# A change to a kernel

A Trainium2 kernel in Tile. Each change is traced through the code before it is run; then its result is given, and at the end why.

## The inputs

From the reference program:

~~~python
D_MODEL = 1024
BATCH = 1
SEQ = 1024
DEPTH = 1
CTX_LEN = 256
GRID_W = 64
D_MIX = 1024
HEAD_DIM = 64
N_Q_HEADS = 8
N_KV_HEADS = 2
Q_PER_KV = N_Q_HEADS // N_KV_HEADS
D_ATTN = N_Q_HEADS * HEAD_DIM
D_KV = N_KV_HEADS * HEAD_DIM
N_GM_GROUPS = 8
GM_GROUP_DIM = 64
D_GM = N_GM_GROUPS * GM_GROUP_DIM
CHUNK = 128
Q_BLOCK = 128
D_IN = D_ATTN + 2 * D_KV + 2 * D_GM
ROPE_THETA = 10000.0
N_EXPERTS = 16
CAPACITY_FACTOR = 2
EXPERT_FF = 2048
EPS = 1e-6
kernel_name = "hybrid_gqa_gmlp_ecmoe_dit_layer"
_drawn_inputs = setup_inputs
def setup_inputs(seed: int = 0) -> dict:
    key = jax.random.key(seed)
    ks = jax.random.split(key, 21)
    f32 = jnp.float32
    L = DEPTH
    def nrm(k, shape, s):
        return jax.random.normal(k, shape, f32) * s
    return {
        "x": nrm(ks[0], (BATCH, SEQ, D_MODEL), 1.0),
        "c": nrm(ks[1], (BATCH, D_MODEL), 1.0),
        "ctx": nrm(ks[2], (BATCH, CTX_LEN, D_MODEL), 1.0),
        "c_ctx": nrm(ks[3], (D_MODEL,), 1.0),
        "w_mod": nrm(ks[4], (L, D_MODEL, 6 * D_MODEL), D_MODEL ** -0.5),
        "b_mod": nrm(ks[5], (L, 6 * D_MODEL), 0.02),
        "g_mix": 1.0 + nrm(ks[6], (L, D_MODEL), 0.02),
        "g_ffn": 1.0 + nrm(ks[7], (L, D_MODEL), 0.02),
        "w_in": nrm(ks[8], (L, D_MODEL, D_IN), D_MODEL ** -0.5),
        "q_gain": 1.0 + nrm(ks[9], (L, HEAD_DIM), 0.02),
        "k_gain": 1.0 + nrm(ks[10], (L, HEAD_DIM), 0.02),
        "v_gain": 1.0 + nrm(ks[11], (L, D_GM), 0.02),
        "w_s": nrm(ks[12], (L, N_GM_GROUPS, CHUNK, CHUNK), CHUNK ** -0.5),
        "b_s": 1.0 + nrm(ks[13], (L, N_GM_GROUPS, CHUNK), 0.02),
        "w_out": nrm(ks[14], (L, D_MIX, D_MODEL), D_MIX ** -0.5),
        "w_router": nrm(ks[15], (L, D_MODEL, N_EXPERTS), D_MODEL ** -0.5),
        "w1": nrm(ks[16], (L, N_EXPERTS, D_MODEL, EXPERT_FF), D_MODEL ** -0.5),
        "w3": nrm(ks[17], (L, N_EXPERTS, D_MODEL, EXPERT_FF), D_MODEL ** -0.5),
        "w2": nrm(ks[18], (L, N_EXPERTS, EXPERT_FF, D_MODEL), EXPERT_FF ** -0.5),
        "g_final": 1.0 + nrm(ks[19], (D_MODEL,), 0.02),
    }
def setup_inputs(seed=0):
    import zlib
    import numpy as np
    out = dict(_drawn_inputs(seed))
    spreads = {}
    factors = {'ctx': 4.481,
     'g_mix': 2.947,
     'g_ffn': 2.778,
     'q_gain': 8.0,
     'k_gain': 8.0,
     'v_gain': 4.111,
     'b_s': 3.405,
     'g_final': 2.832}
    for name, (base, spread) in spreads.items():
        noise = np.random.default_rng([zlib.crc32(name.encode()), seed]).standard_normal(out[name].shape)
        drawn = base * np.exp(spread * noise) if base else spread * noise
        out[name] = __import__('jax').numpy.asarray(drawn.astype(out[name].dtype))
    for name, factor in factors.items():
        out[name] = (out[name] * factor).astype(out[name].dtype)
    return out
~~~

## The kernel

This version passes the check below. Parts that the changes do not touch are left out, as marked.

~~~python
from contextlib import ExitStack
from itertools import chain, cycle
import concourse.bass as bass
import concourse.tile as tile
from concourse import mybir
from concourse._compat import with_exitstack
F32 = mybir.dt.float32
F32R = mybir.dt.float32r
BF = mybir.dt.bfloat16
I32 = mybir.dt.int32
AF = mybir.ActivationFunctionType
OP = mybir.AluOpType
AX = mybir.AxisListType
PSUM = bass.MemoryType.PSUM
P = 128
D = 1024
S = 1024
CTX = 256
NT = S // P
NC = CTX // P
NK = NT + NC
DJ = D // P
HD = 64
NQ = 8
NKV = 2
QPK = NQ // NKV
NE = 16
CAP = 128
# ... lines 29 to 37 left out
def layer(ctx: ExitStack, tc: tile.TileContext, a, out, dbg=None):
    nc = tc.nc
    dbg = dbg or {}
    def pool(name, bufs=1, side=None, **kw):
        return tc.alloc_tile_pool(name=name, bufs=bufs, side=side, reuse_waits="tile", **kw)
# ... lines 43 to 45 left out
    rawp = pool("rawp", 2, side="right")
    whl = pool("whl", 6, side="right")
    def w_pair():
        return [[whl.tile([P, 2, 512], F32R, name=n) for n in ("whi", "wlo")] for _ in range(2)]
    def w_part(pair, jj):
        return [w[:, jj % 2, :] for w in pair[jj // 2]]
    ident = consts.tile([P, P], F32, name="ident")
    nc.gpsimd.memset(ident, 1.0)
    nc.gpsimd.affine_select(out=ident, in_=ident, compare_op=OP.is_equal, fill=0.0, base=0,
                            pattern=[[-1, P]], channel_multiplier=1)
    sel4 = consts.tile([4, 2], F32, name="sel4")
    nc.vector.tensor_add(sel4, ident[:4, 0:2], ident[:4, 2:4])
# ... lines 58 to 62 left out
    def rsqrt_mean(dst, ss, n, w):
        nc.vector.tensor_scalar(dst, ss, 1.0 / n, EPS, op0=OP.mult, op1=OP.add)
        nc.gpsimd.tensor_tensor(dst, dst, mhalf[:, :w], op=OP.pow)
# ... lines 66 to 70 left out
    modl = consts.tile([P, 32], F32, name="modl")
    B1, B2 = modc[:, 0:8, :], modl[:, 8:16]
    G1 = consts.tile([P, DJ, 2], F32, name="G1")
    G2 = consts.tile([P, DJ], F32, name="G2")
    wr = consts.tile([P, DJ, NE], F32, name="wr")
    brow = consts.tile([P, NE], F32, name="brow")
    affs32 = consts.tile([P, NT + 1, NE], F32, name="affs")
    affs = affs32[:, :NT]
    nc.gpsimd.memset(affs32[:, NT:], 0.0)
    gate = consts.tile([P, NE], F32, name="gate")
    idx = consts.tile([P, NE], I32, name="idx")
    mixp = pool("mixp")
    HA = [mixp.tile([P, 2, DJ, P], F32R, name=f"H{i}") for i in range(2)]
    gms = pool("gms")
    def gm_tiles(dt):
        return [gms.tile([P, 2048], dt, name=f"gm{i}") for i in range(2)]
    kvp = pool("kvp")
# ... lines 88 to 94 stand in the diff
        return [kvp.tile([P, 4, DJ, P], dt, name=n) for n in ("HL1", "HH1")]
    def h_part(w, t):
        return (HA[t // 2][:, t % 2] if t < 4 else HH1[:, t - 4]) if w == 0 else HL[t // 4][:, t % 4]
    psA = pool("psA", 1, space=PSUM)
    xs = pool("xs", 1, side="right")
    mS = tc.manual_schedule()
    mS.__enter__()
    vecs = xs.tile([NV, P], F32, name="vecs")
    nc.scalar.activation(csil[:, 0, 0:1], onec, AF.Silu)
    for r0, n, src in ((0, 8, "c"), (8, 8, "c_ctx")):
        nc.sync.dma_start(vecs[r0:r0 + n], a[src].rearrange("(r p) -> r p", p=P))
    pv = psA.tile([P, 512], F32, name="tp", bufs=3)
    nc.tensor.transpose(pv[:, :16], vecs[:16], ident[:16, :16])
    nc.scalar.activation(csil.rearrange("p j i -> p i j"), pv[:, :16].rearrange("p (i j) -> p i j", i=2), AF.Silu)
    nc.vector.tensor_copy(c4[:, :, 0:2], csil)
    nc.vector.tensor_sub(c4[:, :, 2:4], csil, c4[:, :, 0:2].bitcast(F32))
    def split_to(hi, lo, src, eng=None):
        nc.scalar.copy(hi, src)
        (eng or nc.vector).tensor_tensor(lo, src, hi.bitcast(F32), op=OP.subtract)
    XS = {}
    gm4 = gm_tiles(F32)
    def x_load(kt):
        XS[kt] = gm4[kt // 2 - 2][:, kt % 2 * D:(kt % 2 + 1) * D] if 4 <= kt < 8 else xs.tile(
            [P, D], F32, name="x", bufs=4)
        nc.sync.dma_start(XS[kt], a["x"][kt * P:(kt + 1) * P, :] if kt < NT else
                          a["ctx"][(kt - NT) * P:(kt - NT + 1) * P, :])
    def x_prep(kt):
        x = XS[kt]
# ... lines 123 to 126 left out
        yield
        nc.vector.tensor_scalar(x, x, r, None, op0=OP.mult)
        yield
    def x_steps(kts):
        gs = [x_prep(kt) for kt in kts]
        next(gs[0])
        for g, g2 in zip(gs, gs[1:] + [iter(())]):
            next(g2, None)
            yield
            next(g)
            yield
    LOW_P = ((2, 4, 6), (), ())
    def modulate(g, n, j):
        i = 1 if g == 2 else 0
        pt = psA.tile([P, 512], F32, name="tp", bufs=3)[:, :n * P]
        for t in range(n):
            nc.tensor.transpose(pt[:, t * P:(t + 1) * P], XS[g * 4 + t][:, j * P:(j + 1) * P], ident)
        h = xs.tile([P, 512], F32, name="h", bufs=2)[:, :n * P]
        pv, hv = (w.rearrange("p (t c) -> p t c", t=n) for w in (pt, h))
        parts = [(slice(0, 2), HA[0]), (slice(2, 4), HA[1])] if g == 0 else [(slice(0, n), HH1 if g == 1 else HHC[0])]
        nc.scalar.activation(h, pt, AF.Identity, scale=G1[:, j, i:i + 1], bias=B1[:, j, i:i + 1])
        for t, hi in parts:
            nc.vector.tensor_copy(hi[:, :, j, :], hv[:, t])
        for t, hi in parts:
            (nc.gpsimd if j in LOW_P[g] else nc.vector).tensor_tensor(HL[g][:, t, j, :], hv[:, t], hi[:, :, j, :].bitcast(F32),
                                                                      op=OP.subtract)
    def kv_group(g, side, steps):
        n = 2 if g == 2 else 4
        ps = [psA.tile([P, 512], F32, name="pj", bufs=4) for _ in range(n)]
        if g == 0:
            modulate(g, n, 0)
            modulate(g, n, 1)
            split_to(*wkv2, rkv[:, 2:4, :])
        for j in range(DJ):
# ... lines 161 to 168 left out
            for t in range(n):
                hh = (HHC[0][:, t] if g == 2 else h_part(0, g * 4 + t))[:, j, :]
                hl = HL[g][:, t, j, :]
                nc.tensor.matmul(ps[t][:, :256], hh, wkv[j // 4][0][:, j % 4, :], start=(j == 0), stop=False)
                nc.tensor.matmul(ps[t][:, :256], hh, wkv[j // 4][1][:, j % 4, :], start=False, stop=False)
                nc.tensor.matmul(ps[t][:, :256], hl, wkv[j // 4][0][:, j % 4, :], start=False, stop=(j == DJ - 1))
            for _ in range(steps[j]):
                next(side, None)
        for t in range(n):
            kt = g * 4 + t
            nc.scalar.copy(kraw[:, kt], ps[t][:, :128].rearrange("p (g d) -> p g d", g=NKV))
            nc.scalar.copy(V[:, kt * NKV:(kt + 1) * NKV], ps[t][:, 128:256].rearrange("p (g d) -> p g d", g=NKV))
    pm1 = psA.tile([P, 512], F32, name="pk", bufs=1)[:, :32].rearrange("p (b i) -> p b i", i=2)
    wraw = [rawp.tile([P, 4, 512], F32, name="raw") for _ in range(2)]
# ... lines 183 to 185 left out
    wraw += [rawp.tile([P, 4, 512], F32, name="raw") for _ in range(2)]
# ... lines 187 to 189 left out
    def mod_rows(n):
        jh = n % 2
        if jh == 0:
            XS["pr"] = psA.tile([P, 512], F32, name="pj", bufs=4)
        pr = XS["pr"]
        pair = w_pair()
        if n < 7:
            for h in range(2):
                split_to(*pair[h], wraw[n][:, h * 2:h * 2 + 2, :])
        for jj in range(4):
            j = jh * 4 + jj
            wh, wl = w_part(pair, jj)
            if n == 7:
                split_to(wh, wl, wraw[n][:, jj, :])
            nc.tensor.matmul(pr[:4, :], c4[:, j, :], wh, start=(j == 0), stop=False)
            nc.tensor.matmul(pr[:4, :], c4[:, j, :], wl, start=False, stop=(j == DJ - 1))
    def mod_columns(n, pr):
        mr = xs.tile([P, 512], F32, name="h", bufs=2)[:4]
        nc.vector.tensor_copy(mr, pr[:4, :])
# ... lines 209 to 216 left out
    for kt in range(4):
        x_load(kt)
    pr = None
    for n in range(8):
        mod_rows(n)
        if n == 2:
            pv = psA.tile([P, 512], F32, name="tp", bufs=3)
            nc.tensor.transpose(pv[:, :NV], vecs, ident[:NV, :NV])
            nc.vector.tensor_copy(colv, pv[:, :NV])
            gmixc, gffnc, bmodc, bsc, gfc = (colv[:, i:j] for i, j in ((16, 24), (24, 32), (32, 80), (80, 88), (88, 96)))
        if n % 2 == 0 and n:
            mod_columns(n // 2 - 1, pr)
        pr = XS["pr"]
        if n == 3:
# ... lines 231 to 234 left out
            for kt in range(4, 8):
                x_load(kt)
    wkv = w_pair()
    xst = x_steps(range(4))
    next(xst)
    mod_columns(3, pr)
    for _ in range(2):
# ... lines 242 to 245 left out
    for _ in xst:
# ... lines 247 to 249 left out
    wraw = [rawp.tile([P, 4, 512], F32, name="raw") for _ in range(2)]
# ... lines 251 to 266 left out
    for kt in (8, 9):
# ... lines 268 to 270 left out
    HHC = []
# ... lines 272 to 286 left out
    def at(s, k, f, *args):
        plan.setdefault((s, k), []).append((f, args))
    wst = [wb, [None, None], [None, None]]
    wrest = rawp.tile([P, 4, 512], F32, name="raw")
# ... lines 291 to 299 left out
        for jj in range(4):
# ... lines 301 to 304 left out
    wg = rawp.tile([P, 4, 512], F32, name="raw")
    gs = {}
    def g_load(n):
        if n < 64:
            cb, j = divmod(n, DJ)
            nc.sync.dma_start(wg[:, n % 4, :], a["w_mod"][j * P:(j + 1) * P, 2048 + cb * 512:2560 + cb * 512])
    def g_unit(n):
        cb, j = divmod(n, DJ)
# ... lines 313 to 320 left out
        if j == 2 and cb:
            gs["pm"] = psA.tile([P, 512], F32, name="pk", bufs=1)
            for b_ in range(4):
                nc.tensor.matmul(gs["pm"][:, b_:b_ + 1], gs[cb - 1][:, b_ * P:(b_ + 1) * P], onec, start=True, stop=True)
        if j == 4 and cb:
            c = (cb - 1) * 4
            nc.vector.tensor_tensor(modl[:, c:c + 4], gs["pm"][:, :4], bmodc[:, 16 + c:20 + c], op=OP.add)
# ... lines 328 to 338 left out
    def k_norm(step):
        kv = kraw.rearrange("p t g d -> p (t g) d")
        if step == 0:
            ks["big"] = pq_.tile([P, NK, NKV, HD], F32, name="big")
            ks["ss"] = pq_.tile([P, NK * NKV], F32, name="kss")
            nc.scalar.activation(ks["big"], kraw, AF.Square)
        big, ss = ks["big"], ks["ss"]
        if step == 1:
            nc.vector.tensor_reduce(out=ss, in_=big.rearrange("p t g d -> p (t g) d"), axis=AX.X, op=OP.add)
            rsqrt_mean(ss, ss, HD, NK * NKV)
        if step == 2:
            nc.vector.tensor_tensor(kv, kv, ss.unsqueeze(2).to_broadcast([P, NK * NKV, HD]), op=OP.mult)
        if step == 3:
            nc.vector.tensor_tensor(kv, kv, kgb[:, None, :].to_broadcast([P, NK * NKV, HD]), op=OP.mult)
        if step == 4:
            ks["kr"] = pq_.tile([P, NT, NKV * 2, 32], F32, name="kr")
        tk = big.rearrange("p t g d -> p (t g d)")[:, :NT * 128].rearrange("p (t g s i) -> p t g s i", t=NT, g=NKV, s=2)
        xk = kraw[:, :NT].rearrange("p t g (s i) -> p t g s i", s=2)
        sb = sinT.unsqueeze(2).to_broadcast([P, NT, NKV, 32])
        if step == 4:
            nc.vector.tensor_tensor(ks["kr"], kraw[:, :NT].rearrange("p t g (s i) -> p t (g s) i", s=2),
                                    cosT.unsqueeze(2).to_broadcast([P, NT, NKV * 2, 32]), op=OP.mult)
# ... lines 361 to 367 left out
    def k_pair(t2, step):
        if step == 0:
            kd = ks["kd"] = pq_.tile([P, 2, NKV, 2, HD], F32, name="vp")
            for s_ in range(2):
                kt = t2 * 2 + s_
                src = ks["kr"][:, kt].rearrange("p (g s) i -> p g (s i)", g=NKV) if kt < NT else kraw[:, kt]
                nc.vector.tensor_copy(kd[:, s_], src.unsqueeze(2).to_broadcast([P, NKV, 2, HD]))
        if step == 1:
            pk = psA.tile([P, 512], F32, name="tp", bufs=3)
            ks["pk"] = pk.rearrange("p (g t) -> p g t", g=NKV)
            for s_ in range(2):
                for g in range(NKV):
                    nc.tensor.transpose(pk[:, (g * 2 + s_) * P:(g * 2 + s_ + 1) * P],
                                        ks["kd"][:, s_, g].rearrange("p a d -> p (a d)"), ident)
        kc = K1[:, :, t2 * 2 * P:(t2 + 1) * 2 * P]
        if step == 2:
            nc.scalar.copy(kc, ks["pk"])
        if step == 3:
            nc.vector.tensor_sub(kc[HD:], ks["pk"][HD:], kc[HD:].bitcast(F32))
    for step in range(7):
        at(1 + step, 5, k_norm, step)
    for t2 in range(NK // 2):
        for step in range(4):
            at(9 + t2, 1 + step * 2, k_pair, t2, step)
    def ws_transposed():
        for h in range(2):
            pw = psA.tile([P, 512], F32, name="tp", bufs=3)
            for g in range(4):
                nc.tensor.transpose(pw[:, g * P:(g + 1) * P], wsr[:, h * 4 + g, :], ident)
            nc.scalar.copy(wsT[:, h * 4:h * 4 + 4, :], pw.rearrange("p (g i) -> p g i", g=4))
    at(0, 7, ws_transposed)
    ps = {}
    vst = {}
    def v_norm(t):
        vg = vst[t] = pq_.tile([P, 512], F32, name="vv", bufs=2)
        nc.scalar.activation(vg, ps[t], AF.Gelu)
# ... lines 404 to 412 left out
    def v_mix(t, hf):
        pm = vst["pm", hf] = psA.tile([P, 512], F32, name="tp", bufs=3).rearrange("p (g s d) -> p g s d", g=4, s=2)
        for gg in range(4):
            nc.tensor.matmul(pm[:, gg], wsT[:, hf * 4 + gg, :], vst["vp"][:, hf * 4 + gg], start=True, stop=True)
    def v_bias(t, hf):
        for s_ in range(2):
            nc.vector.tensor_tensor(
                gmall[t + s_].rearrange("p (g d) -> p g d", g=8)[:, hf * 4:hf * 4 + 4, :], vst["pm", hf][:, :, s_, :],
                bsc[:, hf * 4:hf * 4 + 4].unsqueeze(2).to_broadcast([P, 4, 64]), op=OP.add)
# ... lines 422 to 430 left out
    def u_gate(s):
        u = pq_.tile([P, 512], F32, name="vv", bufs=2)
        nc.scalar.activation(u, ps[s], AF.Gelu)
# ... lines 434 to 436 left out
    qall = []
    def q_tables():
        g = qgb[:, None].to_broadcast([P, NT, 2, 32])
        nc.gpsimd.tensor_tensor(cosG, cosT.unsqueeze(2).to_broadcast([P, NT, 2, 32]), g, op=OP.mult)
        nc.gpsimd.tensor_tensor(sinG, sinT.unsqueeze(2).to_broadcast([P, NT, 2, 32]), g, op=OP.mult)
    at(14, 7, q_tables)
    qst = {}
    def q_norm(t):
        if t == 0:
            qst["tmp"] = pq_.tile([P, NK, NKV, HD], F32, name="big").rearrange("p t g d -> p (t g d)")
        sq = qst["tmp"][:, :512]
        nc.scalar.activation(sq, ps[2 * NT + t], AF.Square)
        ss = qst["ss", t] = kvp.tile([P, NQ], F32, name="ss", bufs=2)
        nc.vector.tensor_reduce(out=ss, in_=sq.rearrange("p (h d) -> p h d", h=NQ), axis=AX.X, op=OP.add)
        rsqrt_mean(ss, ss, HD, NQ)
    def q_gain(t):
# ... lines 453 to 459 stand in the diff
            for h in range(NQ):
                nc.scalar.activation(qn[:, h], ps[2 * NT + t][:, h * HD:(h + 1) * HD], AF.Copy,
                                     scale=qst["ss", t][:, h:h + 1])
        else:
            nc.vector.tensor_tensor(qn, ps[2 * NT + t].rearrange("p (h d) -> p h d", h=NQ),
                                    qst["ss", t].unsqueeze(2).to_broadcast([P, NQ, HD]), op=OP.mult)
    def q_rotate(t):
        qn = qst[t]
        xv = qn.rearrange("p h (s i) -> p h s i", s=2)
        if t % 4 == 0:
# ... lines 470 to 489 stand in the diff
    at(10, 0, small_loads)
    hflat = [w.rearrange("p t j c -> p (t j c)") for w in (HL[0], HL[1], HH1)]
    K2 = hflat[0][:, :2560].rearrange("p (g k) -> p g k", g=NKV)
    QAB = [[hflat[0][:, 2560:3072], hflat[0][:, 3072:3584]], [hflat[0][:, 3584:], hflat[1][:, 3584:]]]
    VH, VL = (hflat[i][:, :(1 + 2 * NK * NKV) * HD] for i in (1, 2))
    def k_second(g):
        nc.scalar.copy(K2[:HD, g], K1[:HD, g])
    def k_ones():
        nc.gpsimd.memset(K2[HD:].bitcast(F32), 1.0 / HD)
    def exp_table():
        nc.scalar.activation(junk, onec, AF.Exp)
    def v_ones():
        for w, val in ((VH, 1.0), (VL, 0.0)):
            w = w.rearrange("p (b d) -> p b d", d=HD)
            nc.gpsimd.memset(w[:, ::2, :].bitcast(F32), val)
    def v_split():
        hi, lo = (w.rearrange("p (b d) -> p b d", d=HD)[:, 1::2, :] for w in (VH, VL))
        split_to(hi, lo, V)
    at(17, 1, exp_table)
    at(20, 1, k_ones)
    at(20, 2, k_second, 0)
    at(21, 2, k_second, 1)
    at(23, 7, v_ones)
    at(24, 3, v_split)
    HORD = (0, 2, 1, 3)
    U = {}
# ... lines 516 to 563 stand in the diff
    for sk in ((18, 6), (19, 2), (19, 3), (19, 4), (19, 5), (20, 0)) + tuple(
            (s, k) for s in (20, 21, 22) for k in (2, 4, 6, 7)) + ((23, 0), (23, 3), (23, 4), (23, 5), (23, 6), (23, 6)):
        at(*sk, head0, 1)
    for s in range(NS):
        n, t = divmod(s, NT)
        p = ps[s] = psA.tile([P, 512], F32, name="pj", bufs=4)
        hh, hl = h_part(0, t), h_part(1, t)
        for j in range(DJ):
            hi, lo = w_part(wst[n][j // 4], j % 4)
            nc.tensor.matmul(p, hh[:, j, :], hi, start=(j == 0), stop=False)
            nc.tensor.matmul(p, hh[:, j, :], lo, start=False, stop=False)
            nc.tensor.matmul(p, hl[:, j, :], hi, start=False, stop=(j == DJ - 1))
            for f, args in plan.pop((s, j), ()):
                f(*args)
    for sk in sorted(plan):
        for f, args in plan[sk]:
            f(*args)
    for _ in h0:
        pass
    pa.release()
    pq_.release()
    pb_ = pool("pb", 1)
    q_gain(NT - 1)
    mS.__exit__(None, None, None)
    psA.release()
    def dump(name, tl):
# ... lines 590 to 605 stand in the diff
        nc.vector.tensor_copy(brow, pr[:, :NE])
# ... lines 607 to 613 stand in the diff
        g = u % NKV
        pst = psB.tile([P, 512], F32, name="st", bufs=2)
        nc.tensor.matmul(pst, K1[:, g, kt * P:(kt + 1) * P], QA, start=True, stop=False)
# ... lines 617 to 650 stand in the diff
        nc.sync.dma_start(raw, rows(a["w_out"], jh * 512, 512, cb * 512, 512))
        if later is None:
            pair = w_pair()
# ... lines 654 to 660 stand in the diff
        else:
            later.append(raw)
# ... lines 663 to 672 stand in the diff
            CT["x", t] = CP["p"].tile([P, D], F32, name="xr", bufs=3)
            nc.sync.dma_start(CT["x", t], a["x"][t * P:(t + 1) * P, :])
        if step == 1:
            m = (raw5 if t else rawp).tile([P, 2, DJ, P], F32R, name="raw")
# ... lines 677 to 683 stand in the diff
        if step == 3:
            nc.scalar.copy(mh[:, 4:, :], CT["g"].rearrange("p (j t) -> p j t", j=4))
# ... lines 686 to 713 stand in the diff
    gtp = pool("gtp", side="right")
    raw2 = pool("raw2", 3, side="right")
    raw4 = pool("raw4", 2, side="right")
    raw5 = pool("raw5", 2)
    rt = pool("rt", side="right")
    pe_ = pool("pe", 1, side="right")
    psC = pool("psC", 1, space=PSUM)
    pc_ = pool("pc", 1, side="right")
    w4 = [raw4.tile([P, 4, 512], F32R, name="raw") for _ in range(2)]
    wob[1][1] = [[w[:, h * 2:h * 2 + 2, :] for w in w4] for h in range(2)]
    upper = pc_.tile([P, P], BF, name="upper")
    nc.gpsimd.memset(upper, 1.0)
    nc.gpsimd.affine_select(out=upper, in_=upper, compare_op=OP.is_gt, fill=0.0, base=0,
                            pattern=[[1, P]], channel_multiplier=-1)
    ones_bf = pc_.tile([P, P], BF, name="ones_bf")
    nc.vector.memset(ones_bf, 1.0)
    slots = rt.tile([P, CAP], BF, name="slots")
    nc.gpsimd.iota(slots, pattern=[[1, CAP]], base=1, channel_multiplier=0, allow_small_or_imprecise_dtypes=True)
# ... lines 732 to 737 left out
    nc.vector.tensor_copy(info[:, :, :, 1], pio[:, :, None].to_broadcast([P, NT, NE]))
    def cleaners(x, n):
        d = n // 2
        while d:
# ... lines 742 to 747 left out
            yield
# ... lines 749 to 753 left out
    def sort_chunk(t, src):
# ... lines 755 to 762 left out
        for i in range(n):
# ... lines 764 to 768 left out
            yield
        if t == NT - 1:
            x = pc_.tile([NE, CAP], F32, name="bit", bufs=4)
            for q in range(4):
                (nc.scalar.copy if q == 3 else nc.vector.tensor_copy)(x[:, q * 32:(q + 1) * 32], l[q * 32:q * 32 + NE, :])
            yield
# ... lines 775 to 777 left out
            yield
            l = yield from cleaners(y, 32)
        x = pc_.tile([NE, CAP], F32, name="bit", bufs=4)
        runs(x[:, None, :], l[:, None, :h], l[:, None, CAP - 1:h - 1:-1], h)
        yield
        x = yield from cleaners(x, h)
        if 0 < t < NT - 1:
            y = pc_.tile([NE, CAP], F32, name="bit", bufs=4)
            nc.vector.tensor_tensor(y, TOP["x"], x[:, ::-1], op=OP.max)
            yield
            x = yield from cleaners(y, CAP)
        if t < NT - 1:
            y = pc_.tile([NE, CAP], F32, name="top", bufs=2)
# ... lines 791 to 793 left out
        yield
    def c_cuts(t):
        return ((0, 4), (4, 4)) if t < NT - 1 else ((0, 4), (4, 2), (6, 2))
    def c_proj(t, k, j):
        j0, n = c_cuts(t)[k]
        if j == 0:
            CT["ps", k] = psC.tile([P, 512], F32, name="pj", bufs=3)
        ps, (mh, ml) = CT["ps", k][:, :n * P], CT["m", t]
        c0 = j0 % 4 * P
        hi, lo = (w[:, c0:c0 + n * P] for w in w_part(wob[j0 // 4][j // 4], j % 4))
        nc.tensor.matmul(ps, mh[:, j, :], hi, start=(j == 0), stop=False)
        nc.tensor.matmul(ps, mh[:, j, :], lo, start=False, stop=False)
        nc.tensor.matmul(ps, ml[:, j, :], hi, start=False, stop=(j == DJ - 1))
    def c_half(t, k):
        if k == 0:
            CT["sq", t] = pc_.tile([P, 4], F32, name="sq", bufs=3)
        j0, n = c_cuts(t)[k]
        xh_ = CT["x", t][:, j0 * P:(j0 + n) * P]
        nc.vector.tensor_add(xh_, CT["ps", k][:, :n * P], xh_)
        jk = pc_.tile([P, 512], BF, name="jk", bufs=1)
        k = (0, 1, 3)[k]
        nc.scalar.activation(jk[:, :n * P], xh_, AF.Square, accum_out=CT["sq", t][:, k:k + 1])
    def c_mean(t, k):
        sq = CT["sq", t]
# ... lines 818 to 827 left out
    def c_norm(t):
        xr = CT["x", t]
        nc.sync.dma_start(acc[t * P:(t + 1) * P, :], xr)
        xn = pc_.tile([P, D], F32, name="xn", bufs=2)
        nc.scalar.mul(xn, xr, CT["sq", t][:, 2:3])
        nc.sync.dma_start(xn2d[t * P:(t + 1) * P, :], xn)
    def c_turn(t, k):
        CT["t"] = psC.tile([P, 512], F32, name="tp", bufs=2)
        j0, n = c_cuts(t)[k]
        for jj in range(n):
            nc.tensor.transpose(CT["t"][:, jj * P:(jj + 1) * P], CT["x", t][:, (j0 + jj) * P:(j0 + jj + 1) * P], ident)
    def c_copy(t, k):
        n = c_cuts(t)[k][1]
        CT["xT"] = pc_.tile([P, 4, P], F32, name="xT", bufs=2)
        nc.scalar.copy(CT["xT"][:, :n], CT["t"][:, :n * P].rearrange("p (j t) -> p j t", j=n))
    def c_logits(t, k):
        if k == 0:
            CT["pl", t] = psC.tile([P, 512], F32, name="pr", bufs=3)
        j0, n = c_cuts(t)[k]
        for jj in range(n):
            j = j0 + jj
            nc.tensor.matmul(CT["pl", t][:, :NE], CT["xT"][:, jj, :], wr[:, j, :], start=(j == 0), stop=(j == DJ - 1))
    def c_soft(t, step):
        if step == 0:
            CT["lg"] = lg = pc_.tile([P, NE], F32, name="lg", bufs=2)
            CT["st"] = st = pc_.tile([P, 4], F32, name="stt", bufs=2)
            nc.vector.scalar_tensor_tensor(lg, CT["pl", t][:, :NE], CT["sq", t][:, 2:3], brow, op0=OP.mult, op1=OP.add)
            nc.vector.tensor_reduce(out=st[:, 0:1], in_=lg, axis=AX.X, op=OP.max, negate=True)
            nc.scalar.activation(lg, lg, AF.Exp, bias=st[:, 0:1], accum_out=st[:, 1:2])
        lg, st = CT["lg"], CT["st"]
        if step == 1:
            nc.vector.reciprocal(st[:, 2:3], st[:, 1:2])
            nc.vector.tensor_scalar(affs[:, t, :], lg, st[:, 2:3], None, op0=OP.mult)
        if step > 1 and t == NT - 1:
            if step == 2:
                dst = pc_.tile([P, 32], F32, name="adl")
# ... lines 864 to 866 left out
        if step == 2:
            CT["pT"] = psC.tile([P, 512], F32, name="pr", bufs=3)
            nc.tensor.transpose(CT["pT"][:NE, :P], affs[:, t, :], ident)
        if step == 3:
            dst = pc_.tile([NE, CAP], F32, name="adst", bufs=2)
# ... lines 872 to 874 left out
        for _ in range(n):
# ... lines 876 to 878 left out
    m1, m2, m3, m4 = ((w,) for w in (("mix", "H0"), ("gm", "gm0"), ("mix", "H1"), ("gm", "gm1")))
# ... lines 880 to 901 left out
    raws, after = {}, {}
    PLACE = [ONCE.get(n) for n in range(len(BLK))]
    for n, pl in zip([n for n in range(len(BLK)) if n not in ONCE], chain(FIRST, cycle(TURN))):
# ... lines 905 to 911 left out
    after = {k: [n for p, n in after if p == k] for k, _ in after}
    early, mid, behind = ([n for n in after[None] if any(p in ps for p, _ in PLACE[n])] for ps in (
        ("raw1", "raw2", "pe"), ("mix", "gm", "raw5", "raw4"), ("pd", "raw6")))
    def load(n, gate=None):
        if n >= len(BLK):
            return
        ts = [pools[p].tile([P, 4 // len(PLACE[n]), 512], F32, name=nm) for p, nm in PLACE[n]]
# ... lines 919 to 926 left out
    pairs, freed, held = {}, [], []
# ... lines 928 to 957 left out
    for jj in range(4):
# ... lines 959 to 996 left out
        for f, args in plan.pop((NT, p_), ()):
# ... lines 998 to 1000 left out
    for n, _ in enumerate(CT["last"]):
# ... lines 1002 to 1005 left out
    def parts(dst3, src):
# ... lines 1007 to 1023 left out
    pth = psC.tile([P, 512], F32, name="pr", bufs=3)
# ... lines 1025 to 1029 left out
    pp_ = psC.tile([P, 512], F32, name="pr", bufs=3)
# ... lines 1031 to 1036 left out
    above = pc_.tile([P, 1, NE], BF, name="above")
# ... lines 1038 to 1041 left out
    for _ in range(3):
# ... lines 1043 to 1073 left out
            px = psD.tile([P, 512], F32, name="tp", bufs=2)
# ... lines 1075 to 1086 left out
    XE, G = {}, {}
# ... lines 1088 to 1096 left out
        for jj in range(4):
# ... lines 1098 to 1101 left out
        for jj in range(4):
# ... lines 1103 to 1115 left out
    def h_turn(i):
        G["ph"] = psD.tile([P, 512], F32, name="tp", bufs=2)
        for k in range(4):
            nc.tensor.transpose(G["ph"][:, k * P:(k + 1) * P], G["s"][:, k * P:(k + 1) * P], ident)
# ... lines 1120 to 1125 left out
    def y_scale(e, cb):
        if cb == 0:
            G["ye"] = pe_.tile([P, D], F32, name="ye")
        sl = slice(cb * 512, (cb + 1) * 512)
# ... lines 1130 to 1152 left out
        for hf in range(2):
            G["gfp"].append(psD.tile([P, 512], F32, name="tp", bufs=2))
            nc.scalar.copy(G["gfp"][hf], G["gf"][:, hf * 512:(hf + 1) * 512])
    def z_late(t):
# ... lines 1157 to 1161 left out
        else:
            for hf in range(2):
                sl = slice(hf * 512, (hf + 1) * 512)
# ... lines 1165 to 1180 left out
    for hf in range(2):
# ... lines 1182 to 1212 left out
        pw = psD.tile([P, 512], F32, name="tp", bufs=2)
        for _ in range(n):
            nc.tensor.matmul(pw, XE["w"][:, 0, :P], XE["w"][:, 0, :], start=True, stop=True)
    XE["w"] = pairs[0][0]
    for hf in range(2):
# ... lines 1218 to 1221 left out
    for _ in pst:
# ... lines 1223 to 1263 left out
    for h, (n, hf, i, w, part) in enumerate(HALF):
# ... lines 1265 to 1272 left out
        pr = pairs.pop(h)
# ... lines 1274 to 1277 left out
        if w == "w2":
# ... lines 1279 to 1281 left out
            hi, lo = (x.rearrange("p a b -> p (a b)") for x in pr)
            th, tl = (G[n, i - 1][:, part, :] for n in ("th", "tl"))
            fst, lst = q == 0 and part == 0, q == 3 and part == 3
            for cb in range(2):
                sl = slice(cb * 512, (cb + 1) * 512)
# ... lines 1287 to 1301 left out
        for f, args in plan.pop((i, k), ()):
# ... lines 1303 to 1306 left out
    def y_last(cb):
        sl = slice(cb * 512, (cb + 1) * 512)
        py, ar = PY[NE - 1][cb], G["ar"][:, sl]
# ... lines 1310 to 1316 left out
    for cb in range(2):
        sl = slice(cb * 512, (cb + 1) * 512)
        for part in range(4):
            hi, lo = (x.rearrange("p a b -> p (a b)") for x in last[part])
# ... lines 1321 to 1364 left out
~~~

## The check

Each version is built for the chip and then run in the instruction-level simulator with its race detector on. The run must end, and the outputs must be finite and agree with the reference within bounds. A version can fail by a data race, a semaphore race, a deadlock, NaN or inf, wrong values, a read of memory that it has not written, or a refusal by the build. The simulator fills memory that was never written with NaN and refuses most reads of bytes that still belong to an earlier tile. Tile gives a tile its slot at its first write; tiles of one tag take their slots in the order in which the code first writes them, while other ready work may be reordered; a deadlock over slots is found when the kernel is built.

## Change 1, to the kernel above

~~~diff
--- before.py
+++ after.py
@@ -88,7 +88,7 @@
     K1 = kvp.tile([P, NKV, NK * P], F32R, name="K1")
     V = kvp.tile([P, NK * NKV, HD], F32, name="V")
     cosG, sinG = (kvp.tile([P, NT, 2, 32], F32, name=n) for n in ("cosG", "sinG"))
-    QD = [kvp.tile([P, NQ, 2, HD], F32, name="qd")]
+    QD = kvp.tile([P, NQ, 2, HD], F32, name="qd")
     pa = pool("pa", 1)
     HL = [kvp.tile([P, 4, DJ, P], F32R, name="HL0")]
     def h1_tiles(dt):
@@ -453,7 +453,7 @@
         if t < NT - 1:
             qn = pq_.tile([P, NQ, HD], F32, name="vv", bufs=2)
         else:
-            qn = pb_.tile([P, 512], F32, name="pf", bufs=4).rearrange("p (h d) -> p h d", h=NQ)
+            qn = pb_.tile([P, 512], F32, name="qn").rearrange("p (h d) -> p h d", h=NQ)
             qst["tmp"] = None
         qst[t] = qn
         if 3 <= t < NT - 1:
@@ -470,20 +470,23 @@
             w = mixp.tile([P, 2048], F32, name=f"H{t // 4}")
             qall.extend(w[:, i * 512:(i + 1) * 512] for i in range(4))
         dv = qall[t].rearrange("p (h s i) -> p h s i", h=NQ, s=2)
-        ts = qst["tmp"][:, 512:1024] if t < NT - 1 else pb_.tile([P, 512], F32, name="pf", bufs=4)
+        ts = qst["tmp"][:, 512:1024] if t < NT - 1 else pb_.tile([P, 512], F32, name="qt")
         tv = ts.rearrange("p (h s i) -> p h s i", h=NQ, s=2)
         nc.vector.tensor_tensor(dv, xv, cosG[:, t, None].to_broadcast([P, NQ, 2, 32]), op=OP.mult)
+        yield
         for i in range(2):
             nc.vector.tensor_tensor(tv[:, :, i, :], xv[:, :, 1 - i, :],
                                     sinG[:, t, None, 1 - i].to_broadcast([P, NQ, 32]), op=OP.mult)
+        yield
         nc.vector.tensor_sub(dv[:, :, 0, :], dv[:, :, 0, :], tv[:, :, 0, :])
         nc.vector.tensor_add(dv[:, :, 1, :], dv[:, :, 1, :], tv[:, :, 1, :])
+        yield
     for t in range(NT):
         s = 2 * NT + t
         at(s + 1, 0, q_norm, t)
         if t < NT - 1:
             at(s + 1, 4, q_gain, t)
-            at(*((s + 1, 7) if t == NT - 2 else (s + 2, 1)), q_rotate, t)
+            at(*((s + 1, 7) if t == NT - 2 else (s + 2, 1)), lambda t: list(q_rotate(t)), t)
     def small_loads():
         nc.sync.dma_start(qgb.rearrange("p s i -> p (s i)"), bcast(a["q_gain"], HD))
         nc.sync.dma_start(wr, a["w_router"].rearrange("(j p) e -> p j e", p=P))
@@ -516,48 +519,65 @@
     def head(u, psum, tags):
         ptile = lambda k: psum.tile([P, 512], F32, name=tags[k][0], bufs=tags[k][1])
         t, g = divmod(u, NKV)
-        if g == 0:
-            qd = QD[0]
-            nc.vector.tensor_copy(qd, qall[t].rearrange("p (h d) -> p h d", h=NQ).unsqueeze(2).to_broadcast(
-                [P, NQ, 2, HD]))
+        QA, QB = QAB[0][u % 2], QAB[1][u % 2]
+        st = {}
+        def double():
+            if g == 0:
+                nc.scalar.copy(QD, qall[t].rearrange("p (h d) -> p h d", h=NQ).unsqueeze(2).to_broadcast([P, NQ, 2, HD]))
+        def turn(s):
+            if s == 0:
+                st["pq"] = ptile(0)
+            nc.tensor.transpose(st["pq"][:, s * P:(s + 1) * P], QD[:, g * QPK + HORD[s]].rearrange("p a d -> p (a d)"),
+                                ident)
+        def high():
+            nc.scalar.copy(QA, st["pq"])
+        def low():
+            nc.vector.tensor_sub(QB[:HD], st["pq"][:HD], QA[:HD].bitcast(F32))
+            st["mx"] = kvp.tile([P, QPK, 3], F32, name="mx", bufs=2)
+        def most(n):
+            pm, mx = ptile(1), st["mx"]
+            hp, k = divmod(n, 5)
+            if k < 4:
+                h, pp = hp * 2 + k // 2, k % 2
+                nc.tensor.matmul(pm, QA[:, h * P:(h + 1) * P], K1[:, g, pp * 512:(pp + 1) * 512], start=True, stop=True)
+                nc.vector.tensor_reduce(out=mx[:, h, pp:pp + 1], in_=pm, axis=AX.X, op=OP.max)
+            else:
+                for hh_ in range(2):
+                    h = hp * 2 + hh_
+                    nc.tensor.matmul(pm[:, hh_ * 256:(hh_ + 1) * 256], QA[:, h * P:(h + 1) * P], K1[:, g, 1024:1280],
+                                     start=True, stop=True)
+                nc.vector.tensor_reduce(out=mx[:, hp * 2:hp * 2 + 2, 2:3].rearrange("p h o -> p (h o)"),
+                                        in_=pm.rearrange("p (h k) -> p h k", h=2), axis=AX.X, op=OP.max)
+        def top():
+            st["m4"] = kvp.tile([P, QPK], F32, name="m4", bufs=2)
+            nc.vector.tensor_reduce(out=st["m4"], in_=st["mx"], axis=AX.X, op=OP.max, negate=True)
+        def spread(h):
+            if h == 0:
+                st["pm"] = ptile(0)
+            nc.tensor.transpose(st["pm"][:, h * P:(h + 1) * P], st["m4"][:, h:h + 1].to_broadcast([P, P]), ident)
+        def done():
+            nc.scalar.copy(QB[HD:], st["pm"][HD:])
+            U[u] = (QA, QB)
+        return dict(double=double, turn=turn, high=high, low=low, most=most, top=top, spread=spread, done=done)
+    def in_order(f):
+        f["double"]()
+        yield
+        for s in range(QPK):
+            f["turn"](s)
             yield
-        qd = QD[0]
-        pq = ptile(0)
-        for s, h in enumerate(HORD):
-            nc.tensor.transpose(pq[:, s * P:(s + 1) * P], qd[:, g * QPK + h].rearrange("p a d -> p (a d)"), ident)
+        f["high"]()
+        f["low"]()
+        yield
+        for n in range(10):
+            f["most"](n)
             yield
-        QA, QB = QAB[0][u % 2], QAB[1][u % 2]
-        nc.scalar.copy(QA, pq)
-        nc.vector.tensor_sub(QB[:HD], pq[:HD], QA[:HD].bitcast(F32))
-        yield
-        mx = kvp.tile([P, QPK, 3], F32, name="mx", bufs=2)
-        for hp in range(2):
-            for hh_ in range(2):
-                h = hp * 2 + hh_
-                for pp in range(2):
-                    pa_ = ptile(1)
-                    nc.tensor.matmul(pa_, QA[:, h * P:(h + 1) * P], K1[:, g, pp * 512:(pp + 1) * 512], start=True,
-                                     stop=True)
-                    nc.vector.tensor_reduce(out=mx[:, h, pp:pp + 1], in_=pa_, axis=AX.X, op=OP.max)
-                    yield
-            pc = ptile(1)
-            for hh_ in range(2):
-                h = hp * 2 + hh_
-                nc.tensor.matmul(pc[:, hh_ * 256:(hh_ + 1) * 256], QA[:, h * P:(h + 1) * P], K1[:, g, 1024:1280],
-                                 start=True, stop=True)
-                yield
-            nc.vector.tensor_reduce(out=mx[:, hp * 2:hp * 2 + 2, 2:3].rearrange("p h o -> p (h o)"),
-                                    in_=pc.rearrange("p (h k) -> p h k", h=2), axis=AX.X, op=OP.max)
-        m4 = kvp.tile([P, QPK], F32, name="m4", bufs=2)
-        nc.vector.tensor_reduce(out=m4, in_=mx, axis=AX.X, op=OP.max, negate=True)
-        yield
-        pmx = ptile(0)
+        f["top"]()
+        yield
         for h in range(QPK):
-            nc.tensor.transpose(pmx[:, h * P:(h + 1) * P], m4[:, h:h + 1].to_broadcast([P, P]), ident)
+            f["spread"](h)
             yield
-        nc.scalar.copy(QB[HD:], pmx[HD:])
-        U[u] = (QA, QB)
-    h0 = head(0, psA, (("tp", 3), ("tp", 3)))
+        f["done"]()
+    h0 = in_order(head(0, psA, (("tp", 3), ("tp", 3))))
     def head0(n):
         for _ in range(n):
             next(h0, None)
@@ -590,16 +610,18 @@
         if name in dbg:
             nc.gpsimd.dma_start(dbg[name], tl)
     psB = pool("psB", 1, space=PSUM)
+    mB = tc.manual_schedule()
+    mB.__enter__()
     gt1b = pb_.tile([P, D], F32, name="gt1b")
-    def row_form(psum, dst, cols, hf):
-        pb = psum.tile([P, 512], F32, name="tp", bufs=2)
+    def row_form(psum, dst, cols, hf, bufs=2):
+        pb = psum.tile([P, 512], F32, name="tp", bufs=bufs)
         for jj in range(4):
             j = hf * 4 + jj
             nc.tensor.transpose(pb[:, jj * P:(jj + 1) * P], cols[:, j:j + 1].to_broadcast([P, P]), ident)
         nc.scalar.copy(dst[:, hf * 512:(hf + 1) * 512], pb)
     def gates():
         nc.vector.scalar_tensor_tensor(G2, modl[:, 16:24], 1.0, gffnc, op0=OP.add, op1=OP.mult)
-        pr = psB.tile([P, 512], F32, name="tp", bufs=2)
+        pr = psB.tile([P, 512], F32, name="tp", bufs=1)
         for j in range(DJ):
             nc.tensor.matmul(pr[:, :NE], B2[:, j:j + 1].to_broadcast([P, P]), wr[:, j, :], start=(j == 0),
                              stop=(j == DJ - 1))
@@ -607,7 +629,7 @@
         nc.vector.tensor_tensor(wr, wr, G2.unsqueeze(2).to_broadcast([P, DJ, NE]), op=OP.mult)
         yield
         for hf in range(2):
-            row_form(psB, gt1b, modl[:, 0:8], hf)
+            row_form(psB, gt1b, modl[:, 0:8], hf, 1)
             yield
     def scores(u, kt):
         QA, QB = U[u]
@@ -617,34 +639,40 @@
         nc.tensor.matmul(pst, K2[:, g, kt * P:(kt + 1) * P], QB, start=False, stop=True)
         pf = pb_.tile([P, 512], F32, name="pf", bufs=4)
         nc.scalar.activation(pf, pst, AF.Exp, scale=HD ** -0.5)
-        ph = pb_.tile([P, 512], F32R, name="ph", bufs=LAG + 1)
-        if kt in PH_ACT or (u == 0 and kt == 0):
+        return pf
+    def halves(kt, pf):
+        ph = pb_.tile([P, 512], F32R, name="ph", bufs=LAG)
+        if kt not in PH_DVE:
             nc.scalar.copy(ph, pf)
         else:
             nc.vector.tensor_copy(ph, pf)
-        pl = pb_.tile([P, 512], F32R, name="pl", bufs=LAG + 1)
-        (nc.vector if kt in PL_DVE else nc.gpsimd).tensor_tensor(pl, pf, ph.bitcast(F32), op=OP.subtract)
+        pl = pb_.tile([P, 512], F32R, name="pl", bufs=LAG)
+        nc.gpsimd.tensor_tensor(pl, pf, ph.bitcast(F32), op=OP.subtract)
         return ph, pl
-    def values(u, k, ph, pl):
+    def values(u, k, ph, pl, o):
         t, g = divmod(u, NKV)
-        if k == 0:
+        if k == 0 and o == 0:
             U["po", u] = psB.tile([P, 512], F32, name="po", bufs=2)
-        po = U["po", u]
         b = (k * NKV + g) * 2 * HD
-        for o, blk in enumerate((slice(b + HD, b + 3 * HD), slice(b, b + 2 * HD))):
-            sl = slice(o * 256, (o + 1) * 256)
-            for n, (st, mv) in enumerate(((VH, ph), (VL, ph), (VH, pl))):
-                nc.tensor.matmul(po[:, sl], st[:, blk], mv[:, sl], start=(k == 0 and o == 0 and n == 0),
-                                 stop=(k == NK - 1 and n == 2), skip_group_check=True)
-        if k == NK - 1:
-            del U["po", u], U[u]
-            rec = pb_.tile([P, 256], F32, name="rec", bufs=1)
-            nc.scalar.copy(rec[:HD], po[HD:, 0:256])
-            nc.scalar.copy(rec[HD:], po[:HD, 256:512])
-            U["rec"] = nc.vector.reciprocal(rec, rec)
-            dst = qall[t][:, g * 256:(g + 1) * 256]
-            nc.vector.tensor_mul(dst[:HD], po[:HD, 0:256], rec[:HD])
-            nc.vector.tensor_mul(dst[HD:], po[HD:, 256:512], rec[HD:])
+        blk = slice(b, b + 2 * HD) if o else slice(b + HD, b + 3 * HD)
+        sl = slice(o * 256, (o + 1) * 256)
+        for n, (st, mv) in enumerate(((VH, ph), (VL, ph), (VH, pl))):
+            nc.tensor.matmul(U["po", u][:, sl], st[:, blk], mv[:, sl], start=(k == 0 and o == 0 and n == 0),
+                             stop=(k == NK - 1 and n == 2), skip_group_check=True)
+    def divide(u):
+        t, g = divmod(u, NKV)
+        po = U.pop(("po", u))
+        del U[u]
+        rec = pb_.tile([P, 256], F32, name="rec", bufs=1)
+        nc.scalar.copy(rec[:HD], po[HD:, 0:256])
+        nc.scalar.copy(rec[HD:], po[:HD, 256:512])
+        yield
+        nc.vector.reciprocal(rec, rec)
+        yield
+        dst = qall[t][:, g * 256:(g + 1) * 256]
+        nc.vector.tensor_mul(dst[:HD], po[:HD, 0:256], rec[:HD])
+        nc.vector.tensor_mul(dst[HD:], po[HD:, 256:512], rec[HD:])
+        yield
     wob = [[None, None], [None, None]]
     def w_out(cb, jh, later=None):
         raw = rawp.tile([P, 4, 512], F32, name="raw")
@@ -654,7 +682,10 @@
         for jj in range(4):
             nc.vector.tensor_tensor(raw[:, jj, :], raw[:, jj, :], gt1b[:, cb * 512:(cb + 1) * 512], op=OP.mult)
             if later is None:
-                split_to(*w_part(pair, jj), raw[:, jj, :])
+                hi, lo = w_part(pair, jj)
+                nc.scalar.copy(hi, raw[:, jj, :])
+                yield
+                nc.vector.tensor_sub(lo, raw[:, jj, :], hi.bitcast(F32))
             yield
         if later is None:
             wob[cb][jh] = pair
@@ -663,10 +694,9 @@
     wlast = []
     NU = NT * NKV
     LAG = 5
-    PL_DVE, PH_ACT = (), (0, 2, 4, 5, 6, 8)
+    PH_DVE = (7, 8, 9)
     parts = {}
-    nxt = iter(())
-    side = chain(gates(), w_out(0, 0), w_out(0, 1), w_out(1, 0), w_out(1, 1, wlast))
+    side = chain(q_rotate(NT - 1), gates(), w_out(0, 0), w_out(0, 1), w_out(1, 0), w_out(1, 1, wlast))
     CT, CP = {}, {"ps": psB}
     def c_load(t, step):
         if step == 0:
@@ -677,7 +707,7 @@
             mh, ml = CT["m", t] = m[:, 0], m[:, 1]
             split_to(mh[:, :4, :], ml[:, :4, :], qall[t].rearrange("p (j t) -> p j t", j=4), nc.gpsimd)
         if step == 2:
-            CT["g"] = CP["ps"].tile([P, 512], F32, name="tp", bufs=2)
+            CT["g"] = CP["ps"].tile([P, 512], F32, name="tp", bufs=2 if t else 1)
             for jj in range(4):
                 nc.tensor.transpose(CT["g"][:, jj * P:(jj + 1) * P], gmall[t][:, jj * P:(jj + 1) * P], ident)
         mh, ml = CT["m", t] if step else (None, None)
@@ -686,28 +716,48 @@
         if step == 4:
             nc.vector.tensor_sub(ml[:, 4:, :], CT["g"].rearrange("p (j t) -> p j t", j=4), mh[:, 4:, :].bitcast(F32))
     C_AT = 12
+    HEAD = {(0, 0): (("turn", 0), ("turn", 1)), (0, 1): (("turn", 2), ("turn", 3), ("high",)), (1, 0): (("low",),),
+            (1, 1): (("most", 0),), (2, 0): (("most", 1),), (2, 1): (("most", 2),), (3, 0): (("most", 3),),
+            (3, 1): (("most", 4),), (4, 0): (("most", 5),), (5, 1): (("most", 6),), (6, 1): (("most", 7),),
+            (7, 0): (("most", 8),), (7, 1): (("most", 9), ("top",)),
+            (8, 1): (("spread", 0), ("spread", 1), ("spread", 2), ("spread", 3), ("done",))}
+    SIDE = ((0, 0), (4, 1), (9, 0))
+    fresh, fin, nxt = None, iter(()), None
+    def place(u, kt, half):
+        if kt == 9 and half == 1 and u + 2 < NU:
+            H[u + 2] = head(u + 2, psB, (("tp", 1), ("ap", 3)))
+            H[u + 2]["double"]()
+        if u + 1 < NU:
+            for name, *args in HEAD.get((kt, half), ()):
+                H[u + 1][name](*args)
+        if u and (kt, half) in SIDE:
+            next(side, None)
+    H = {1: head(1, psB, (("tp", 1), ("ap", 3)))}
     for i in range(NU * NK + LAG):
         u, kt = divmod(i, NK)
-        if i < NU * NK:
-            if kt == 0:
-                nxt = head(u + 1, psB, (("tp", 2), ("ap", 2))) if u + 1 < NU else iter(())
-            parts[i] = scores(u, kt)
-            for _ in range(3 if kt < NK - 1 else 99):
-                if next(nxt, 0) == 0:
-                    break
-        if u >= 3 and i % 6 == 0:
-            next(side, None)
-        if i == LAG + NK:
-            with tc.issue_after(U["rec"].ins):
-                q_rotate(NT - 1)
+        if fresh:
+            parts[i - 1] = halves((i - 1) % NK, fresh)
+        fresh = scores(u, kt) if i < NU * NK else None
+        place(u, kt, 0)
+        next(fin, None)
         if i >= LAG:
-            values(*divmod(i - LAG, NK), *parts.pop(i - LAG))
+            values(*divmod(i - LAG, NK), *parts[i - LAG], 0)
+        place(u, kt, 1)
+        if i >= LAG:
+            v, k = divmod(i - LAG, NK)
+            values(v, k, *parts.pop(i - LAG), 1)
+            if k == NK - 1:
+                fin = divide(v)
+                next(fin)
         if i >= NU * NK - C_AT and (i - NU * NK + C_AT) % 2 == 0 and i < NU * NK - C_AT + 8:
             c_load(0, 1 + (i - NU * NK + C_AT) // 2)
+    for _ in fin:
+        pass
     for _ in side:
         pass
     for t in range(NT):
         dump(f"o{t}", qall[t])
+    mB.__exit__(None, None, None)
     psB.release()
     pb_.release()
     kvp.release()
~~~

### Trace

1. The diff, hunk by hunk.
   - `QD` becomes a bare tile instead of a one-element list; same shape and tag `qd`.
   - `q_gain` for t = 7 takes the new tag `qn` of `pb_` instead of `pf`.
   - `q_rotate` takes the new tag `qt` for t = 7 and becomes a generator with three yields. The scheduled calls wrap it in `list(...)`.
   - `head` returns a dict of pieces; `in_order` runs them for unit 0 on psA.
   - `mB = tc.manual_schedule()` opens before the attention loop and closes after the dumps.
   - psB tag `tp` drops from 2 slots to 1 in `gates`, `row_form`, `c_load` (t = 0) and `head`; `ap` rises from 2 to 3.
   - `scores` is split into `scores` and `halves`; `ph` and `pl` drop from `LAG + 1` to `LAG`.
   - `values` handles one half per call; `divide` is a generator.
   - `w_out` yields more often, and `side` now begins with `q_rotate(NT - 1)`.
   - `HEAD`, `SIDE` and `place` fix where each piece is issued.

2. PSUM banks of psB. The tags are `st` 2, `tp` 1, `ap` 3 and `po` 2, each tile one 2 KiB bank, so 8 of 8 banks per partition. It fits.

3. SBUF of `pb_`. `ph` and `pl` go from 6 to 5 slots of 2 KiB each, which frees 4 KiB; `qn` and `qt` add 2 KiB each. Net growth is zero.

4. Are five `ph` slots enough? At trip i, `halves` writes part i-1 while parts i-5 to i-2 are still unconsumed, which makes five live. Part i-6 had its last matmul in trip i-1, before this write. At i = 5 the live parts are 0 to 4. At i = 160 `halves` handles 159 and `fresh` becomes None. Five slots suffice.

5. The `QD` double buffer. Unit 0's double is written by `in_order` when g = 0, and unit 1 reuses it at u = 0, (0,0) and (0,1). `H[2]["double"]()` comes at u = 0, (9,1), after those turns. `qall[1]` was written during mS. For t = 7, `H[14]` doubles at u = 12, while `q_rotate(7)` finishes its arithmetic at the third side call, during u = 1. Every writer precedes its reader.

6. `QAB` reuse. Unit u+1 writes index (u+1) % 2 in `high` at (0,1) of unit u. The last scores of unit u-1, which used that slot, came at kt = 9 of the previous unit, earlier on PE. `U[u + 1]` is set at (8,1) in `done`, before `scores(u + 1, 0)`. This closes.

7. The `po` banks and `divide`. Unit v ends at i = 10v + 14. Its first divide stage runs in that trip and the next two stages in the two trips after it (for unit 15, after the loop, in `for _ in fin`). Unit v+1 takes the other slot, and v+2 starts ten trips later. No order problem appears.

8. Now the single `tp` slot. Its users within one unit are `pq` (first written by `turn(0)`, last read by `low`), `pm` (`spread(0)` to `done`), and whatever the side generator takes. For u + 1 < 16 the table issues `turn(0)` and `turn(1)` at (0,0), `turn(2)`, `turn(3)` and `high` at (0,1), and `low` at (1,0). So `pq` holds the slot from (0,0) to (1,0). `pm` lives wholly inside (8,1).

9. Which side calls fall inside that span? `SIDE = ((0, 0), (4, 1), (9, 0))`, and `if u and (kt, half) in SIDE: next(side, None)` runs after the HEAD loop of the same `place`.
   - u = 1, (0,0): call 1, `q_rotate(7)` up to its first yield. No PSUM.
   - u = 1, (4,1): call 2, its second part.
   - u = 1, (9,0): call 3, sub and add, stopping at the last yield.
   - u = 2, (0,0): call 4. `q_rotate` returns, `chain` moves to `gates()`, which runs to its first yield.

10. What does `gates` do there? It runs `pr = psB.tile([P, 512], F32, name="tp", bufs=1)` and then eight matmuls `nc.tensor.matmul(pr[:, :NE], B2[:, j:j + 1]..., wr[:, j, :], ...)`. Its first write needs the only `tp` slot. Just before, the same `place(2, 0, 0)` issued `H[3]["turn"](0)` and `H[3]["turn"](1)`, so `pq` of unit 3 holds the slot, two of its four blocks written.

11. Can the slot come free first? `pq` is released after its last accessor, `low`, at (1,0); `high` reads all 512 columns, so it needs `turn(2)` and `turn(3)`. Those are TensorE transposes issued at (0,1), after `pr`'s matmuls. The Trainium skill's TensorE page states that matmuls start and complete in program order, with only LDWEIGHTS pulled ahead. A transpose is a matmul, so it cannot pass a blocked matmul.

12. Could the scheduler move `turn(2)` and `turn(3)` ahead of `pr`? Outside a manual schedule, other ready work may be reordered, and those transposes write a tile that already has its slot. But `mB.__enter__()` covers the whole loop, and the design places each piece by hand, so issue order is the written order. Then `pr` waits for `pq`'s release, which waits for `low`, which waits for `high`, which waits for `turn(2)`, which is queued behind `pr`: a cycle.

13. Could the call count be off by one and miss (0,0)? The first yield of `q_rotate` follows the `dv` multiply, the second the `sinG` loop, the third the add; nothing before the first yields. With u = 0 excluded, call 4 is exactly u = 2, (0,0). The later `row_form` calls, at u = 2 (4,1) and (9,0), find `pq` and `pm` already read, so only the first `gates` call collides.

14. The remaining use: `c_load(0, 2)` takes `tp` at i = 150, in unit 15, where no HEAD pieces run and `pm` of unit 15 was copied at u = 14, (8,1). It closes.

15. Forecast: sizes, lifetimes of `ph`, `pl`, `po`, `QAB` and `QD` all hold. The certain fault is the one-slot `tp` tag taken by `gates` between `turn(1)` and `turn(3)` of unit 3, a wait cycle over the slot in the written order. The build should find that deadlock. The remaining doubt is how strictly the manual schedule keeps TensorE order.

Verdict before the run: it deadlocks (chance of passing: 6 in 100).

### Result

The version deadlocked.

~~~text
DeadlockException: Deadlock detected!
Tile raw_3977 (needed by I-3978, InstDMACopy from kernel.py::679) is waiting for a slot of tag 'raw' (without tag= or offset=, a tile's tag is its name) of pool 'rawp' (bufs=2); all of that tag's slots are held by raw_2827, raw_3443.
Tile tp_2598 (needed by I-2599, InstMatmult from kernel.py::626) is waiting for a slot of tag 'tp' (without tag= or offset=, a tile's tag is its name) of pool 'psB' (bufs=1); all of that tag's slots are held by tp_2594.
If the tiles on a line above must be live at the same time, raise bufs= for their tag or give some of them another tag.
  line 1411, in kernel: with tile.TileContext(nc) as tc:
~~~

## Trying a fix

Steps 10 and 11 hold: tp_2598, needed by the `gates` matmul I-2599, waits on the one `psB` slot, which tp_2594, unit 3's half-turned `pq`, holds. The `raw` line likely follows, as `w_out` awaits `gt1b`. The first `SIDE` place must come after `low`.

~~~diff
--- before.py
+++ after.py
@@ -722,5 +722,5 @@
             (7, 0): (("most", 8),), (7, 1): (("most", 9), ("top",)),
             (8, 1): (("spread", 0), ("spread", 1), ("spread", 2), ("spread", 3), ("done",))}
-    SIDE = ((0, 0), (4, 1), (9, 0))
+    SIDE = ((2, 0), (4, 1), (9, 0))
     fresh, fin, nxt = None, iter(()), None
     def place(u, kt, half):
~~~

At (2, 0) `low` has already been issued, and `gates` writes and reads `pr` within one call, so `tp` is free on both sides. The calls at (4, 1) and (9, 0) miss `pq` and `pm` too. Three calls a unit remain, 45 against the 35 needed, so the `raw` order stays and w_out ends before `c_load`. No space changes. The remaining risk is a second fault that the deadlock hid, such as a semaphore race. Chance of passing: 84 in 100.

The patched version passed the check.

The run confirms that the first `SIDE` place was the fault and that no second one was hidden; the patched version was not run on a chip. The patch cures the fault and gives up only the place of one side call. "45" leaves out two calls at u = 16. No other place needs mending.

## Why change 1 failed

With one slot, a tile's first write waits for the last access of the tile before it, so nothing that this access needs may be queued behind the write. Here the first write of `pr` stood inside the span of `pq`. The access that frees `pq` is `low` on VectorE; through `high` it needs `turn(2)` and `turn(3)`, and these stood behind `pr` on TensorE. The slot count comes from the code and the message; the order comes from `place`, `HEAD` and `SIDE`. Before the change, psB had two `tp` slots and no `mB` there.

On a chip. The build stops while the instructions are being ordered, so no program exists and nothing reaches a chip.

The trace in hindsight. The forecast was right. Steps 9 to 12 decided it and hold. Step 12 took it that the manual schedule keeps the written TensorE order ("issue order is the written order"); the deadlock agrees with that, and with it the doubt left in step 15 goes. The `raw` line of the message was not predicted; it went away with the same block. No second fault was named, and the patched version showed none.

To carry over. When a change cuts the slots of a tag and hand-places pieces under a manual schedule, list each tile's first write and last access in written order, including those of a generator advanced between the pieces. Where a tile opens while all slots of its tag are held, check whether anything that must run before a slot comes free is queued behind that first write.
